# A change to a kernel

A Trainium2 kernel in Tile for eight cores. Each change is traced through the code before it is run; then its result is given, and at the end why.

## The inputs

From the reference program:

~~~python
D_MODEL = 1024
BATCH = 1
SEQ = 1024
DEPTH = 1
CHUNK = 64
HEAD_DIM = 64
SB_HEADS = D_MODEL // 4 // HEAD_DIM
SB_WIDTH = SB_HEADS * HEAD_DIM
SB_BLOCK = 128
LRU_WIDTH = D_MODEL // 2
LRU_BLOCKS = 8
LRU_BLOCK_DIM = LRU_WIDTH // LRU_BLOCKS
LRU_C = 8.0
CONV_WIDTH = 4
SWA_HEADS = D_MODEL // 4 // HEAD_DIM
SWA_KV_HEADS = 2
SWA_GROUP = SWA_HEADS // SWA_KV_HEADS
SWA_WIDTH = SWA_HEADS * HEAD_DIM
SWA_KV_WIDTH = SWA_KV_HEADS * HEAD_DIM
WINDOW = 128
WINDOW_CHUNKS = WINDOW // CHUNK
REL_BUCKETS = 32
REL_MAX_DIST = 128
D_MIX = SB_WIDTH + LRU_WIDTH + SWA_WIDTH
D_IN = 3 * SB_WIDTH + 2 * LRU_WIDTH + SWA_WIDTH + 2 * SWA_KV_WIDTH
D_FF = 4 * D_MODEL
EPS = 1e-6
NEG_INF = -1e30
kernel_name = "hymba_style_sb_rglru_swa_encoder"
_drawn_inputs = setup_float32
def setup_float32(seed: int = 0) -> dict:
    key = jax.random.key(0)
    ks = jax.random.split(key, 20)
    f32 = jnp.float32
    L = DEPTH
    def nrm(k, shape, scale):
        return jax.random.normal(k, shape, f32) * scale
    def gain(k, shape):
        return 1.0 + 0.05 * jax.random.normal(k, shape, f32)
    a0 = jax.random.uniform(ks[10], (L, LRU_WIDTH), f32, 0.9, 0.999)
    return {
        "x": jax.random.normal(ks[0], (BATCH, SEQ, D_MODEL), f32),
        "g_pre_mix": gain(ks[1], (L, D_MODEL)),
        "w_in": nrm(ks[2], (L, D_MODEL, D_IN), D_MODEL ** -0.5),
        "conv_w": nrm(ks[3], (L, CONV_WIDTH, LRU_WIDTH), CONV_WIDTH ** -0.5),
        "conv_b": nrm(ks[4], (L, LRU_WIDTH), 0.01),
        "lru_wa": nrm(ks[5], (L, LRU_BLOCKS, LRU_BLOCK_DIM, LRU_BLOCK_DIM), LRU_BLOCK_DIM ** -0.5),
        "lru_ba": nrm(ks[6], (L, LRU_WIDTH), 0.01),
        "lru_wx": nrm(ks[7], (L, LRU_BLOCKS, LRU_BLOCK_DIM, LRU_BLOCK_DIM), LRU_BLOCK_DIM ** -0.5),
        "lru_bx": nrm(ks[8], (L, LRU_WIDTH), 0.01),
        "lru_lambda": jnp.log(a0) - jnp.log1p(-a0),
        "swa_sinks": nrm(ks[9], (L, SWA_HEADS), 0.5),
        "rel_bias": nrm(ks[11], (REL_BUCKETS, SWA_HEADS), 0.5),
        "g_group": gain(ks[12], (L, D_MIX)),
        "w_out": nrm(ks[13], (L, D_MIX, D_MODEL), D_MIX ** -0.5),
        "g_post_mix": gain(ks[14], (L, D_MODEL)),
        "g_pre_mlp": gain(ks[15], (L, D_MODEL)),
        "w_ff_in": nrm(ks[16], (L, D_MODEL, D_FF), D_MODEL ** -0.5),
        "w_ff_out": nrm(ks[17], (L, D_FF, D_MODEL), D_FF ** -0.5),
        "g_post_mlp": gain(ks[18], (L, D_MODEL)),
    }
def setup_float32(seed=0):
    import zlib
    import numpy as np
    out = dict(_drawn_inputs(seed))
    spreads = {}
    factors = {'lru_ba': 41.591, 'lru_bx': 29.392, 'swa_sinks': 200.0}
    for name, (base, spread) in spreads.items():
        noise = np.random.default_rng([zlib.crc32(name.encode()), seed]).standard_normal(out[name].shape)
        drawn = base * np.exp(spread * noise) if base else spread * noise
        out[name] = __import__('jax').numpy.asarray(drawn.astype(out[name].dtype))
    for name, factor in factors.items():
        out[name] = (out[name] * factor).astype(out[name].dtype)
    return out
def setup_inputs():
    return {k: jnp.asarray(v).astype(jnp.bfloat16) for k, v in setup_float32(0).items()}
~~~

## The kernel

This version passes the check below. Parts that the changes do not touch are left out, as marked.

~~~python
import numpy as np
import ml_dtypes
from concourse import bass, mybir
import concourse.tile as tile
from concourse.libnrt import ArmIdentity
from concourse.kernels.custom_comms.operand import get_peer_info
AF = mybir.ActivationFunctionType
ALU = mybir.AluOpType
AX = mybir.AxisListType
BF = mybir.dt.bfloat16
F32 = mybir.dt.float32
ENG = mybir.EngineType
# ... lines 13 to 28 left out
def _bucket(rel):
# ... lines 30 to 32 left out
    else:
        b = 8 + sum(n >= t for t in (12, 16, 23, 32, 46, 64, 91))
    return b + (16 if rel > 0 else 0)
def _consts():
    bf = ml_dtypes.bfloat16
    ident = np.eye(128, dtype=np.float32)
    q = np.arange(128)[:, None]
    k = np.arange(128)[None, :]
    triT = np.where(q < k, 0.0, NEG).astype(np.float32)
    full = np.full((128, 128), NEG, np.float32)
    none = np.zeros((128, 128), np.float32)
    sbm = [np.concatenate([triT, full], 1), np.concatenate([none, triT], 1)]
    kk = np.arange(256)[None, :]
    lo = np.where(q < 64, 64, 128)
    band = (kk >= lo) & (kk < lo + 128)
    wm = np.where(band, 0.0, NEG).astype(np.float32)
    wm0 = np.where(band & (kk >= 128), 0.0, NEG).astype(np.float32)
    swm = [np.concatenate([wm0, wm], 1), np.concatenate([wm, wm], 1)]
    masks = np.stack([np.concatenate([sbm[i], swm[i]], 1) for i in range(2)])
    onehot = np.zeros((32, 384), np.float32)
    for m in range(384):
        rel = m - 255
        if -127 <= rel <= 63:
            onehot[_bucket(rel), m] = 1.0
    blk = np.zeros((128, 128), np.float32)
    blk[:64, :64] = 1.0 / 256
    blk[64:, 64:] = 1.0 / 256
    ones = np.full((128, 128), 1.0 / 512, np.float32)
    pre = np.full((128, 128), 1.0 / 1024, np.float32)
    ntri = np.where(q >= k, -1.0, 0.0)
    nones = np.full((128, 128), -1.0, np.float32)
    cmat = np.concatenate([ident, blk, ones, pre, ntri, nones], 1)
    return (cmat.astype(bf), masks.astype(bf), onehot.astype(bf))
def kernel(tc, ins, outs):
    nc = tc.nc
    cmat_np, masks_np, onehot_np = _consts()
    cmat_d = nc.inline_tensor(cmat_np, name="c_mat")
    masks_d = nc.inline_tensor(masks_np, name="c_masks")
    oh_d = nc.inline_tensor(onehot_np, name="c_oh")
    toep_d = nc.dram_tensor("toep_scratch", [128, 384], BF)
    groups = [list(range(8))]
    pid = nc.partition_id()
    par = pid % 2
    hd = pid // 2
    xv = ins["x"][0]
    w_in = ins["w_in"][0].rearrange("(k p) f -> p k f", p=128)
    w1v = ins["w_ff_in"][0].rearrange("(k p) f -> p k f", p=128)
    w2v = ins["w_ff_out"][0].rearrange("(k p) f -> p k f", p=128)
    wov = ins["w_out"][0]
    outv = outs[0][0].rearrange("(r p) f -> p r f", p=128)
    gg = ins["g_group"][0]
    mm_ = nc.tensor.matmul
    from contextlib import ExitStack
    with ExitStack() as es:
        es.enter_context(tc.manual_schedule())
        per = es.enter_context(tc.sbuf_pool(name="per", bufs=1))
        pp = es.enter_context(tc.psum_pool(name="pp", bufs=1))
        def ps(name, bank, dt=F32):
            return pp.tile([128, 512 if dt == F32 else 1024], dt, tag=f"p{bank}", name=name)
        w1 = per.tile([128, 8, 4096], BF, name="w1")
        wo = per.tile([128, 8, 1024], BF, name="wo")
        w2a = per.tile([128, 8, 1024], BF, name="w2a")
        xo = per.tile([128, 1024], BF, name="xo")
        gpm = per.tile([128, 1024], BF, name="gpm")
        gpl = per.tile([128, 1024], BF, name="gpl")
        cm = per.tile([128, 768], BF, name="cm")
        ident = cm[:, 0:128]
        blk = cm[:, 128:256]
        on512 = cm[:, 256:384]
# ... lines 102 to 108 stand in the diff
        ggf = per.tile([128, 8], F32, name="ggf")
        ev_ac = per.tile([128, 8, 128], BF, name="ev_ac")
        ev_b = per.tile([128, 4, 128], BF, name="ev_b")
        mine_ac = per.tile([128, 8, 128], BF, name="mine_ac")
        mine_b = per.tile([64, 8, 128], BF, name="mine_b")
        with tc.sbuf_pool(name="pha", bufs=1) as pa:
            xT = pa.tile([128, 8, 1024], BF, name="xT")
            Wk = pa.tile([128, 8, 128], BF, name="Wk")
# ... lines 117 to 127 stand in the diff
            pvf = pa.tile([128, 8], F32, name="pvf")
            sinkb = pa.tile([128, 1], BF, name="sinkb")
            sinkf = pa.tile([128, 1], F32, name="sinkf")
            rb = pa.tile([32, 1], BF, name="rb")
            oh = pa.tile([32, 384], BF, name="oh")
            msk = pa.tile([128, 768], BF, name="msk")
            sbm = msk[:, 0:256]
            swm = msk[:, 256:768].rearrange("p (s f) -> p s f", s=2)
            gw = pa.tile([128, 2, 128], BF, name="gw")
            kT = pa.tile([128, 1152], BF, name="kT")
            vn = pa.tile([128, 9, 128], BF, name="vn")
            qT = pa.tile([128, 512], BF, name="qT")
            rx = pa.tile([128, 515], BF, name="rx")
            rg = pa.tile([128, 512], BF, name="rg")
            nc.scalar.preload_act_table_set("natural_log_exp_and_others")
# ... lines 143 to 148 stand in the diff
                    mm_(d[:, 0:width], lhsT=dmy[:, 0:128], rhs=dmy[:, 0:width], start=True, stop=True)
            def wload(eng, t, c0, off, dyn):
                eng.dma_start(out=t[:, :, c0 : c0 + 64], in_=w_in[:, :, bass.ds(off + dyn * 64, 64)])
# ... lines 152 to 165 stand in the diff
            nc.gpsimd.dma_start(out=prm[0:64, 0:4], in_=ins["conv_w"][0].rearrange("j c -> c j"))
            for i, nm in enumerate(("conv_b", "lru_ba", "lru_bx", "lru_lambda")):
                nc.gpsimd.dma_start(out=prm[0:64, 4 + i : 5 + i], in_=ins[nm].rearrange("o c -> c o"))
            nc.gpsimd.dma_start(out=gw[0:64, 0, 0:64], in_=ins["lru_wa"][0, 0])
            nc.gpsimd.dma_start(out=gw[0:64, 1, 0:64], in_=ins["lru_wx"][0, 0])
            nc.gpsimd.dma_start(out=sinkb[:], in_=ins["swa_sinks"][0:1, :].broadcast_to([128, 1]))
            nc.gpsimd.dma_start(out=msk[:], in_=masks_d[bass.ds(par, 1)].rearrange("o p f -> (o p) f"))
            for half, off in ((0, 768), (1, 0)):
                nc.sync.dma_start(
                    out=wo[64 * half : 64 * half + 64, 0:4, :],
                    in_=wov[off : off + 256, :].rearrange("(h p) n -> p h n", p=64),
                )
            nc.sync.dma_start(out=wo[:, 4:8, :], in_=wov[256:768, :].rearrange("(q c) n -> q c n", c=4))
            nc.sync.dma_start(out=ggp[:, 4:8], in_=gg[256:768].rearrange("(q c) -> q c", c=4))
            for half, off in ((0, 768), (1, 0)):
                nc.sync.dma_start(
                    out=ggp[64 * half : 64 * half + 64, 0:4],
                    in_=gg[off : off + 256].rearrange("(h p) -> p h", p=64),
                )
            nc.sync.dma_start(out=gml[:], in_=ins["g_pre_mlp"][0].rearrange("(k p) -> p k", p=128))
            prev = []
            def bulk(out, in_, after=None):
                d = nc.sync.dma_start(out=out, in_=in_)
                deps = [prev[-2].ins.name] if len(prev) >= 2 else []
                if after is not None:
                    deps.append(after.ins.name)
                for n in deps:
                    tc.add_manual_dep(
                        d.ins, n,
                        mybir.DependencyInfo(mybir.DependencyClass.Sync, mybir.DependencyReason.DATA),
                        reason="pace bulk loads",
                    )
                prev.append(d)
            bulk(xo[:], xv[bass.ds(pid * 128, 128), :])
            bulk(gpm[:], ins["g_post_mix"][0:1, :].broadcast_to([128, 1024]))
            bulk(gpl[:], ins["g_post_mlp"][0:1, :].broadcast_to([128, 1024]))
            pieces = [(w1[:, :, g * 256 : (g + 1) * 256], w1v[:, :, g * 256 : (g + 1) * 256]) for g in range(16)]
            pieces += [(w2a[:, 2 * g : 2 * g + 2, :], w2v[:, 2 * g : 2 * g + 2, :]) for g in range(4)]
            NB = 11
            for p in pieces[:NB]:
                bulk(*p)
            nc.gpsimd.memset(gw[0:64, :, 64:128], 0.0)
            nc.gpsimd.memset(gw[64:128, :, 0:64], 0.0)
            nc.gpsimd.memset(kT[:, 0:128], 0.0)
            nc.gpsimd.memset(vn[:, 0, :], 0.0)
            nc.gpsimd.memset(rx[0:64, 0:3], 0.0)
            nc.gpsimd.memset(mine_ac[:], 0.0)
            def wscale(t):
                for k in range(8):
                    nc.vector.tensor_scalar(t[:, k, :], t[:, k, :], gpref[:, k : k + 1], None, op0=ALU.mult)
            def square(k):
                if k % 2 == 0:
# ... lines 218 to 275 stand in the diff
            tpb = pa.tile([128, 384], BF, name="tpb")
            nc.vector.tensor_copy(tpb[:], tp[:, 0:384])
            bias = pa.tile([128, 256], BF, name="bias")
            skew = bass.AP(tensor=toep_d[:, :].tensor, offset=127, ap=[[383, 128], [1, 256]])
            nc.gpsimd.dma_start(out=toep_d[:, :], in_=tpb[:])
            nc.gpsimd.dma_start(out=bias[:], in_=skew)
            bm = pa.tile([128, 2, 256], BF, name="bm")
            for i in range(2):
# ... lines 284 to 474 stand in the diff
                            lhsT=vn[:, bass.ds(par + 2 * j + b, 1), 0:64].rearrange("p o c -> p (o c)"),
                            rhs=pT[:, 2 * j + b, :], start=b == 0, stop=b == 1)
                macq = mine_ac[:].rearrange("p (j q) t -> p j q t", q=2)
                nc.vector.tensor_copy(macq[0:64, :, bass.ds(par, 1), :].rearrange("p j q t -> p j (q t)"),
                                      osw[0:64, :].rearrange("p (j t) -> p j t", t=128))
                ac_done = nc.scalar.copy(macq[64:128, :, bass.ds(par, 1), :].rearrange("p j q t -> p j (q t)"),
                               osb[64:128, :].rearrange("p (j t) -> p j t", t=128))
                i1 = cc.remote_dma_broadcast_einops(ev_b[:], mine_b[:], remote_sem=r1, rearrange="R (p c) S f -> S (R p) c f", sizes={"c": 4, "p": 16})
# ... lines 483 to 512 stand in the diff
        hb = pb.tile([128, 1024], BF, name="hb")
        uT = pb.tile([128, 8, 128], BF, name="uT")
        for n in range(2):
            c = slice(n * 512, n * 512 + 512)
            jk = pb.tile([128, 512], BF, tag="junk", bufs=2, name=f"jy{n}")
            nc.scalar.activation(jk[:], yps[n][:], AF.Square, accum_out=s1[:, n : n + 1])
            nc.vector.tensor_tensor(t1[:, c], yps[n][:], gpm[:, c], op=ALU.mult)
        nc.vector.tensor_tensor(s1[:, 2:3], s1[:, 0:1], s1[:, 1:2], op=ALU.add)
        nc.scalar.activation(s1[:, 2:3], s1[:, 2:3], AF.Ln, bias=epsT[:, 0:1], scale=1.0 / 1024)
        nc.scalar.activation(s1[:, 2:3], s1[:, 2:3], AF.Exp, scale=-0.5)
        utp = [ps("utp0", 4, BF), ps("utp1", 5, BF)]
        for n in range(2):
            c = slice(n * 512, n * 512 + 512)
            nc.vector.scalar_tensor_tensor(hb[:, c], t1[:, c], s1[:, 2:3], xo[:, c], op0=ALU.mult, op1=ALU.add)
            for k in range(4):
                nc.tensor.transpose(utp[n][:, k * 128 : k * 128 + 128], hb[:, (4 * n + k) * 128 : (4 * n + k) * 128 + 128], ident)
        for k in range(4):
            nc.scalar.activation(uT[:, k, :], utp[0][:, k * 128 : k * 128 + 128], AF.Copy, scale=gmlf[:, k : k + 1])
# ... lines 531 to 537 stand in the diff
            f = ps(f"f{g}", (6, 7, 0, 1)[g % 4])
            for i in range(4):
                ft = g * 4 + i
                for k in range(8):
                    mm_(f[:, i * 128 : i * 128 + 128], lhsT=w1[:, k, ft * 128 : ft * 128 + 128], rhs=uT[:, k, :], start=k == 0, stop=k == 7)
            rl = pb.tile([128, 512], F32, tag="rl", bufs=2, name=f"rl{g}")
            nc.scalar.activation(rl[:], f[:], AF.Relu)
            nc.vector.tensor_tensor(fT[:, 4 * g : 4 * g + 4, :].rearrange("p a t -> p (a t)"), rl[:], rl[:], op=ALU.mult)
            if g == 0:
                for n in range(2):
                    c = slice(n * 512, n * 512 + 512)
                    nc.vector.scalar_tensor_tensor(h1[:, c], t1[:, c], s1[:, 2:3], xo[:, c], op0=ALU.mult, op1=ALU.add)
            if g == 1:
                for n in range(2):
                    c = slice(n * 512, n * 512 + 512)
                    jk = pb.tile([128, 512], BF, tag="junk", bufs=2, name=f"jh{n}")
                    nc.scalar.activation(jk[:], h1[:, c], AF.Square, accum_out=s1[:, 3 + n : 4 + n])
                nc.vector.tensor_tensor(s1[:, 5:6], s1[:, 3:4], s1[:, 4:5], op=ALU.add)
                nc.scalar.activation(s1[:, 5:6], s1[:, 5:6], AF.Ln, bias=epsT[:, 0:1], scale=1.0 / 1024)
                nc.scalar.activation(s1[:, 5:6], s1[:, 5:6], AF.Exp, scale=-1.0)
        t2 = pb.tile([128, 1024], F32, tag="tt", bufs=1, name="t2")
        fin = pb.tile([128, 1024], BF, name="fin")
        for n, (c0, cn) in enumerate(((0, 512), (512, 384), (896, 128))):
            c = slice(c0, c0 + cn)
            y = ps(f"y2{n}", 2 + n)
            for ft in range(32):
                w2, fo = (w2a, ft) if ft < 8 else (w2b, ft - 8)
                mm_(y[:, 0:cn], lhsT=fT[:, ft, :], rhs=w2[:, fo, c], start=ft == 0, stop=ft == 31)
            jk = pb.tile([128, 512], BF, tag="junk", bufs=2, name=f"jz{n}")
            nc.scalar.activation(jk[:, 0:cn], y[:, 0:cn], AF.Square, scale=s1[:, 5:6], accum_out=s2[:, n : n + 1])
            nc.vector.scalar_tensor_tensor(t2[:, c], y[:, 0:cn], s1[:, 5:6], gpl[:, c], op0=ALU.mult, op1=ALU.mult)
            if n == 1:
                nc.vector.tensor_tensor(s2[:, 3:4], s2[:, 0:1], s2[:, 1:2], op=ALU.add)
        nc.vector.tensor_tensor(s2[:, 4:5], s2[:, 2:3], s2[:, 3:4], op=ALU.add)
        nc.scalar.activation(s2[:, 4:5], s2[:, 4:5], AF.Ln, bias=epsT[:, 0:1], scale=1.0 / 1024)
        nc.scalar.activation(s2[:, 4:5], s2[:, 4:5], AF.Exp, scale=-0.5)
        for n in range(2):
            c = slice(n * 512, n * 512 + 512)
# ... lines 576 to 590 stand in the diff
~~~

## The check

Each version is built for the chip and then run in the instruction-level simulator with its race detector on. The run must end, and the outputs must be finite and agree with the reference within bounds. A version can fail by a data race, a semaphore race, a deadlock, NaN or inf, wrong values, a read of memory that it has not written, or a refusal by the build. The simulator fills memory that was never written with NaN and refuses most reads of bytes that still belong to an earlier tile. Tile gives a tile its slot at its first write; tiles of one tag take their slots in the order in which the code first writes them, while other ready work may be reordered; a deadlock over slots is found when the kernel is built. The race detector takes semaphore waits and drains, with what follows from them, as order. Queue order serves between TensorE's matmuls and transposes, except in the row-tile case below; on another engine it does not order a compute instruction's write after an earlier compute instruction's read, whatever the distance. It also counts as data races, when nothing orders them, two engines on one PSUM bank and 32-partition quadrant, reads included; two matmuls from different row tiles of one tiling mode into one bank and quadrant; and two Pool instructions in which different Q7 cores both read or both write the same 16 partitions, the cores being counted from each operand's start partition. A wait on an engine's compute instruction covers its earlier compute instructions. Most reads of SBUF or PSUM bytes last written under another tensor's name are refused, padding included.

## Change 1, to the kernel above

~~~diff
--- before.py
+++ after.py
@@ -102,7 +102,8 @@
         on1k = cm[:, 384:512]
         ntri = cm[:, 512:640]
         nones = cm[:, 640:768]
-        epsT = per.tile([128, 2], F32, name="epsT")
+        dmy = per.tile([128, 512], BF, name="dmy")
+        epsT = per.tile([128, 3], F32, name="epsT")
         gml = per.tile([128, 8], BF, name="gml")
         gmlf = per.tile([128, 8], F32, name="gmlf")
         ggp = per.tile([128, 8], BF, name="ggp")
@@ -117,11 +118,9 @@
             Wr = pa.tile([128, 8, 128], BF, name="Wr")
             Wq = pa.tile([128, 8, 128], BF, name="Wq")
             Wv = pa.tile([128, 8, 128], BF, name="Wv")
-            sq = [pa.tile([128, 1024], BF, tag="sqa", bufs=3, name=f"sq{k}") for k in range(4)]
-            sq += [pa.tile([128, 1024], BF, name=f"sq{k}") for k in range(4, 8)]
-            sqs0 = pa.tile([128, 1024], BF, name="sqs0")
+            sq = [pa.tile([128, 1024], BF, tag="sqa", bufs=4, name=f"sq{k}") for k in range(8)]
+            sqs = [pa.tile([128, 1024], BF, name=f"sqs{i}") for i in range(2)]
             gpref = pa.tile([128, 8], F32, name="gpref")
-            dmy = pa.tile([128, 512], BF, name="dmy")
             rstd = pa.tile([128, 1024], F32, name="rstd")
             gpre = pa.tile([128, 8], BF, name="gpre")
             prm = pa.tile([128, 8], BF, name="prm")
@@ -143,6 +142,7 @@
             nc.vector.memset(dmy[:], 0.0)
             nc.vector.memset(epsT[:, 0:1], EPS)
             nc.vector.memset(epsT[:, 1:2], 1e-18)
+            nc.vector.memset(epsT[:, 2:3], -0.6931471805599453)
             def warm(n, bank, name, width=512):
                 d = ps(name, bank)
                 for _ in range(n):
@@ -152,14 +152,15 @@
             nc.scalar.dma_start(out=gpre[:], in_=ins["g_pre_mix"][0].rearrange("(k p) -> p k", p=128))
             wload(nc.scalar, Wk, 0, 2048, pid // 4)
             wload(nc.scalar, Wk, 64, 256, hd)
-            wload(nc.scalar, Wr, 0, 768, pid)
-            wload(nc.scalar, Wr, 64, 1280, pid)
-            wload(nc.scalar, Wv, 0, 2176, pid // 4)
-            wload(nc.scalar, Wv, 64, 512, hd)
+            wload(nc.scalar, Wq, 0, 1792, hd)
+            wload(nc.scalar, Wq, 64, 0, hd)
+            wload(nc.sync, Wr, 0, 768, pid)
+            wload(nc.sync, Wr, 64, 1280, pid)
             for g in range(4):
                 nc.sync.dma_start_transpose(out=xT[:, 2 * g : 2 * g + 2, :], in_=xv[:, 256 * g : 256 * g + 256])
-            wload(nc.sync, Wq, 0, 1792, hd)
-            wload(nc.sync, Wq, 64, 0, hd)
+                if g == 1:
+                    wload(nc.sync, Wv, 0, 2176, pid // 4)
+                    wload(nc.sync, Wv, 64, 512, hd)
             nc.gpsimd.dma_start(out=cm[:], in_=cmat_d[:, :])
             nc.gpsimd.dma_start(out=rb[:], in_=ins["rel_bias"][:, :])
             nc.gpsimd.dma_start(out=oh[:], in_=oh_d[:, :])
@@ -218,58 +219,64 @@
                     nc.scalar.activation(sq[k][:], xT[:, k, :], AF.Square)
                 else:
                     nc.vector.tensor_tensor(sq[k][:], xT[:, k, :], xT[:, k, :], op=ALU.mult)
-                if k == 1:
-                    nc.vector.tensor_tensor(sqs0[:], sq[0][:], sq[1][:], op=ALU.add)
-                elif 1 < k < 4:
-                    nc.vector.tensor_tensor(sqs0[:], sqs0[:], sq[k][:], op=ALU.add)
+                if k % 4 == 1:
+                    nc.vector.tensor_tensor(sqs[k // 4][:], sq[k - 1][:], sq[k][:], op=ALU.add)
+                elif k % 4 > 1:
+                    nc.vector.tensor_tensor(sqs[k // 4][:], sqs[k // 4][:], sq[k][:], op=ALU.add)
             xq = xT[:].rearrange("p k (j q t) -> p k j q t", q=2, t=128)
             warm(9, 7, "warm0")
             kps = [ps("kps0", 0), ps("kps1", 1)]
             rps = [ps("rps0", 2), ps("rps1", 3)]
-            vps = [ps("vps0", 5), ps("vps1", 6)]
+            qps = ps("qps", 4)
+            vps = [ps("vps0", 5)]
             def proj(dst, w, k):
                 for n in range(2):
                     mm_(dst[n][:], lhsT=w[:, k, :], rhs=xT[:, k, n * 512 : n * 512 + 512], start=k == 0, stop=k == 7)
-            def projv(k):
-                for t in range(8):
-                    mm_(vps[t // 4][:, (t % 4) * 128 : (t % 4) * 128 + 128], lhsT=xT[:, k, t * 128 : t * 128 + 128],
-                        rhs=Wv[:, k, :], start=k == 0 and t % 4 == 0, stop=k == 7, skip_group_check=True)
+            def projq(k):
+                mm_(qps[:], lhsT=Wq[:, k, :], rhs=xq[:, k, :, bass.ds(par, 1), :], start=k == 0, stop=k == 7)
+            def projv(k, h):
+                for t in range(4):
+                    mm_(vps[h][:, t * 128 : t * 128 + 128], lhsT=xT[:, k, (4 * h + t) * 128 : (4 * h + t) * 128 + 128],
+                        rhs=Wv[:, k, :], start=k == 0 and t == 0, stop=k == 7, skip_group_check=True)
             nc.vector.tensor_copy(gpref[:], gpre[:])
+            wscale(Wr)
+            for k in (0, 1):
+                proj(rps, Wr, k)
             wscale(Wk)
             square(0)
             square(1)
-            proj(kps, Wk, 0)
-            proj(kps, Wk, 1)
-            wscale(Wr)
-            proj(rps, Wr, 0)
-            proj(rps, Wr, 1)
+            for k in (0, 1):
+                proj(kps, Wk, k)
+            wscale(Wq)
+            for k in (0, 1):
+                projq(k)
             square(2)
             square(3)
-            proj(kps, Wk, 2)
-            proj(kps, Wk, 3)
-            wscale(Wv)
-            proj(rps, Wr, 2)
-            proj(rps, Wr, 3)
+            for k in (2, 3):
+                proj(rps, Wr, k)
+                proj(kps, Wk, k)
+                projq(k)
             tp = ps("tp", 7)
             mm_(tp[:, 0:384], lhsT=rb[:].broadcast_to([32, 128]), rhs=oh[:], start=True, stop=True)
+            wscale(Wv)
             for k in range(4):
-                projv(k)
+                projv(k, 0)
             sp = pa.tile([128, 4], F32, name="sp")
             nc.vector.tensor_copy(prm[64:128, :], prm[0:64, :])
             nc.vector.tensor_copy(gw[64:128, :, 64:128], gw[0:64, :, 0:64])
             nc.vector.tensor_copy(pvf[:], prm[:])
             nc.vector.tensor_copy(sinkf[:], sinkb[:])
             nb = pa.tile([128, 2], F32, name="nb")
-            nc.vector.tensor_scalar(nb[:], pvf[:, 5:7], -1.0, None, op0=ALU.mult)
+            nc.vector.tensor_scalar(nb[:], pvf[:, 5:7], 0.5, None, op0=ALU.mult)
             lam = pvf[:, 7:8]
             nc.vector.tensor_scalar(sp[:, 0:1], lam, -1.0, None, op0=ALU.mult)
             nc.vector.tensor_tensor(sp[:, 1:2], lam, sp[:, 0:1], op=ALU.max)
             nc.scalar.activation(sp[:, 2:3], sp[:, 1:2], AF.Exp, scale=-1.0)
             nc.scalar.activation(sp[:, 2:3], sp[:, 2:3], AF.Ln, bias=1.0)
             nc.vector.scalar_tensor_tensor(sp[:, 3:4], sp[:, 0:1], 0.0, sp[:, 2:3], op0=ALU.max, op1=ALU.add)
-            c8 = pa.tile([128, 2], F32, name="c8")
-            nc.vector.tensor_scalar(c8[:, 0:1], sp[:, 3:4], -8.0, None, op0=ALU.mult)
-            nc.vector.tensor_scalar(c8[:, 1:2], sp[:, 3:4], 8.0, None, op0=ALU.mult)
+            c4 = pa.tile([128, 2], F32, name="c4")
+            nc.vector.tensor_scalar(c4[:, 0:1], sp[:, 3:4], -4.0, None, op0=ALU.mult)
+            nc.vector.tensor_scalar(c4[:, 1:2], sp[:, 3:4], 4.0, None, op0=ALU.mult)
             diag = pa.tile([128, 4, 128], BF, name="diag")
             for j in range(4):
                 nc.gpsimd.tensor_scalar(diag[:, j, :], ident, pvf[:, j : j + 1], None, op0=ALU.mult)
@@ -284,191 +291,185 @@
                 nc.gpsimd.tensor_tensor(bm[:, i, :], swm[:, i, :], bias[:], op=ALU.add)
             for k in (4, 5):
                 square(k)
+                proj(rps, Wr, k)
+                proj(kps, Wk, k)
+                projq(k)
             for k in (4, 5):
-                proj(kps, Wk, k)
-                proj(rps, Wr, k)
-                projv(k)
+                projv(k, 0)
             square(6)
             square(7)
-            wscale(Wq)
             for k in (6, 7):
                 proj(rps, Wr, k)
-            proj(kps, Wk, 6)
-            ss = [ps("ss0", 7), ps("ss1", 4)]
-            stt_ = [sqs0] + sq[4:8]
+            for k in (6, 7):
+                projq(k)
+            ss = [ps("ss0", 7), ps("ss1", 6)]
             for n in range(2):
                 c = slice(n * 512, n * 512 + 512)
-                for i, t in enumerate(stt_):
-                    mm_(ss[n][:], lhsT=on1k, rhs=t[:, c], start=i == 0, stop=i == 4)
+                for i in range(2):
+                    mm_(ss[n][:], lhsT=on1k, rhs=sqs[i][:, c], start=i == 0, stop=i == 1)
                 nc.scalar.activation(rstd[:, c], ss[n][:], AF.Ln, bias=epsT[:, 0:1])
                 nc.scalar.activation(rstd[:, c], rstd[:, c], AF.Exp, scale=-0.5)
-            proj(kps, Wk, 7)
+            for k in (6, 7):
+                proj(kps, Wk, k)
             rcol = pa.tile([128, 8], F32, name="rcol")
             ssc = ps("ssc", 7)
             for t in range(8):
-                for i, u_ in enumerate(stt_):
-                    mm_(ssc[:, t : t + 1], lhsT=u_[:, t * 128 : t * 128 + 128], rhs=on1k[:, 0:1], start=i == 0, stop=i == 4)
+                for i in range(2):
+                    mm_(ssc[:, t : t + 1], lhsT=sqs[i][:, t * 128 : t * 128 + 128], rhs=on1k[:, 0:1], start=i == 0, stop=i == 1)
             nc.scalar.activation(rcol[:], ssc[:, 0:8], AF.Ln, bias=epsT[:, 0:1])
             nc.scalar.activation(rcol[:], rcol[:], AF.Exp, scale=-0.5)
-            nc.scalar.preload_act_table_set("softplus")
-            qps = ps("qps", 4)
-            for k in range(8):
-                mm_(qps[:], lhsT=Wq[:, k, :], rhs=xq[:, k, :, bass.ds(par, 1), :], start=k == 0, stop=k == 7)
+            nc.scalar.preload_act_table_set("exp_and_others")
             nc.vector.tensor_tensor(rx[0:64, 3:515], rps[0][0:64, :], rstd[0:64, 0:512], op=ALU.mult)
             nc.vector.tensor_tensor(rx[64:128, 3:515], rps[1][0:64, :], rstd[0:64, 512:1024], op=ALU.mult)
             nc.vector.tensor_copy(rx[64:128, 0:3], rx[0:64, 512:515])
+            for k in (6, 7):
+                projv(k, 0)
             xcp = ps("xcp", 7)
             for j in range(4):
                 mm_(xcp[:], lhsT=diag[:, j, :], rhs=rx[:, j : j + 512], start=j == 0, stop=j == 3)
-            projv(6)
-            projv(7)
+            nc.vector.tensor_tensor(rg[0:64, :], rps[0][64:128, :], rstd[64:128, 0:512], op=ALU.mult)
+            nc.vector.tensor_tensor(rg[64:128, :], rps[1][64:128, :], rstd[64:128, 512:1024], op=ALU.mult)
             for t in range(4):
                 nc.scalar.activation(vn[:, 1 + t, :], vps[0][:, t * 128 : t * 128 + 128], AF.Copy, scale=rcol[:, t : t + 1])
+            xc = pa.tile([128, 512], BF, name="xc")
+            nc.vector.tensor_scalar(xc[:], xcp[:], pvf[:, 4:5], None, op0=ALU.add)
+            vps.append(ps("vps1", 6))
+            gr = ps("gr", 5)
+            gi = ps("gi", 7)
+            for k in range(3):
+                projv(k, 1)
+            mm_(gr[:], lhsT=gw[:, 0, :], rhs=xc[:], start=True, stop=True)
+            mm_(gi[:], lhsT=gw[:, 1, :], rhs=xc[:], start=True, stop=True)
+            for k in range(3, 8):
+                projv(k, 1)
             rq = rstd[:].rearrange("p (j q t) -> p j q t", q=2, t=128)
             nc.vector.tensor_tensor(kT[:, 640:1152], kps[1][:], rstd[:, 512:1024], op=ALU.mult)
-            xc = pa.tile([128, 512], BF, name="xc")
-            nc.vector.tensor_scalar(xc[:], xcp[:], pvf[:, 4:5], None, op0=ALU.add)
             nc.vector.scalar_tensor_tensor(
                 qT[:].rearrange("p (j t) -> p j t", t=128), qps[:].rearrange("p (j t) -> p j t", t=128), 0.125,
                 rq[:, :, bass.ds(par, 1), :].rearrange("p j q t -> p j (q t)"), op0=ALU.mult, op1=ALU.mult)
-            nc.vector.tensor_tensor(rg[0:64, :], rps[0][64:128, :], rstd[64:128, 0:512], op=ALU.mult)
-            nc.vector.tensor_tensor(rg[64:128, :], rps[1][64:128, :], rstd[64:128, 512:1024], op=ALU.mult)
             nc.vector.tensor_tensor(kT[:, 128:640], kps[0][:], rstd[:, 0:512], op=ALU.mult)
-            nc.vector.tensor_tensor(
-                vn[:, 5:9, :], vps[1][:].rearrange("p (t c) -> p t c", c=128),
-                rcol[:, 4:8].unsqueeze(2).broadcast_to([128, 4, 128]), op=ALU.mult)
             ge = pa.tile([128, 512], F32, name="ge")
             nc.gpsimd.tensor_tensor(ge[:], rg[:], rg[:], op=ALU.mult)
             nc.gpsimd.tensor_scalar(ge[:], ge[:], 0.044715, 1.0, op0=ALU.mult, op1=ALU.add)
             nc.gpsimd.tensor_tensor(ge[:], ge[:], rg[:], op=ALU.mult)
+            rr = pa.tile([128, 512], F32, name="rr")
+            ig = pa.tile([128, 512], F32, name="ig")
+            th = pa.tile([128, 512], F32, name="th")
+            av = pa.tile([128, 512], F32, name="av")
+            mm = pa.tile([128, 512], F32, name="mm")
+            nc.scalar.activation(rr[:], gr[:], AF.Tanh, scale=0.5, bias=nb[:, 0:1])
+            nc.scalar.activation(ig[:], gi[:], AF.Tanh, scale=0.5, bias=nb[:, 1:2])
+            nc.scalar.activation(th[:], rr[:], AF.Tanh, scale=c4[:, 1:2], bias=c4[:, 1:2])
+            nc.scalar.activation(av[:], rr[:], AF.Exp, scale=c4[:, 0:1], bias=c4[:, 0:1])
+            nc.scalar.activation(mm[:], av[:], AF.Square)
+            nc.scalar.activation(ge[:], ge[:], AF.Tanh, scale=0.7978845608028654)
+            nc.scalar.preload_act_table_set("softplus")
             Lt = pa.tile([128, 2560], BF, name="Lt")
             Et = pa.tile([128, 2560], BF, name="Et")
-            OFF = (0, 512, 1024, 1408, 1792, 2048, 2304, 2432)
+            OFF = (0, 512, 1024, 1536, 2048, 2304, 1920, 1408)
             NQ = (512, 512, 384, 384, 256, 256, 128, 128)
-            GRP = ((0,), (1,), (2,), (3,), (4, 5), (6, 7))
-            def scores(o, b, split):
-                j0 = b // 2
-                kb = kT[64:128, 128 + b * 128 : 256 + b * 128]
-                if split:
+            GRP = ((0,), (1,), (2, 7), (3, 6), (4, 5))
+            BANK = (0, 1, 2, 3, 4)
+            zb = {}
+            def softplus(g):
+                bs = GRP[g]
+                z = ps(f"z{g}", BANK[g])
+                n = 0
+                for b in bs:
+                    o = z[:, n : n + NQ[b]]
+                    zb[b] = o
+                    j0 = b // 2
+                    kb = kT[64:128, 128 + b * 128 : 256 + b * 128]
                     mm_(o[:, 0:128], lhsT=kb, rhs=qT[64:128, j0 * 128 : j0 * 128 + 128], start=True, stop=False)
                     mm_(o[:, 0:128], lhsT=ident, rhs=sbm[:, (b % 2) * 128 : (b % 2) * 128 + 128], start=False, stop=True)
                     if NQ[b] > 128:
                         mm_(o[:, 128 : NQ[b]], lhsT=kb, rhs=qT[64:128, j0 * 128 + 128 : 512], start=True, stop=True)
-                else:
-                    mm_(o[:, 0 : NQ[b]], lhsT=kb, rhs=qT[64:128, j0 * 128 : 512], start=True, stop=False, skip_group_check=True)
-                    mm_(o[:, 0:128], lhsT=ident, rhs=sbm[:, (b % 2) * 128 : (b % 2) * 128 + 128], start=False, stop=False, skip_group_check=True)
-            def softplus(g, bank):
+                    n += NQ[b]
+                zb[bs] = z[:, 0:n]
+                nc.scalar.activation(Lt[:, OFF[bs[0]] : OFF[bs[0]] + n], z[:, 0:n], AF.Softplus)
+            def L(b, c0=0, c1=None):
+                return Lt[:, OFF[b] + c0 : OFF[b] + (NQ[b] if c1 is None else c1)]
+            def weights(b):
+                o, j0 = zb[b], b // 2
+                if j0 < 3:
+                    mm_(o[:, 128 : NQ[b]], lhsT=nones, rhs=R[j0], start=False, stop=False, skip_group_check=True)
+                if b % 2 == 0:
+                    mm_(o, lhsT=nones, rhs=L(b + 1), start=False, stop=False, skip_group_check=True)
+                mm_(o, lhsT=ntri, rhs=L(b), start=False, stop=True, skip_group_check=True)
+            def expw(g):
                 bs = GRP[g]
-                z = ps(f"z{g}", bank)
-                n = 0
-                for b in bs:
-                    scores(z[:, n : n + NQ[b]], b, True)
-                    n += NQ[b]
-                nc.scalar.activation(Lt[:, OFF[bs[0]] : OFF[bs[0]] + n], z[:, 0:n], AF.Softplus)
-            def weights(g, bank):
-                bs = GRP[g]
-                e = ps(f"e{g}", bank)
-                n = 0
-                for b in bs:
-                    o = e[:, n : n + NQ[b]]
-                    scores(o, b, False)
-                    for b2 in range(7, b, -1):
-                        d = 128 * (b2 // 2 - b // 2)
-                        mm_(o[:, d : NQ[b]], lhsT=nones, rhs=Lt[:, OFF[b2] : OFF[b2] + NQ[b2]], start=False, stop=False, skip_group_check=True)
-                    mm_(o, lhsT=ntri, rhs=Lt[:, OFF[b] : OFF[b] + NQ[b]], start=False, stop=True, skip_group_check=True)
-                    n += NQ[b]
-                def finish():
-                    nc.scalar.activation(Et[:, OFF[bs[0]] : OFF[bs[0]] + n], e[:, 0:n], AF.Exp)
-                return finish
-            rr = pa.tile([128, 512], F32, name="rr")
-            ig = pa.tile([128, 512], F32, name="ig")
-            softplus(5, 4)
-            softplus(4, 1)
-            gr = ps("gr", 5)
-            gi = ps("gi", 7)
-            mm_(gr[:], lhsT=gw[:, 0, :], rhs=xc[:], start=True, stop=True)
-            mm_(gi[:], lhsT=gw[:, 1, :], rhs=xc[:], start=True, stop=True)
-            nc.scalar.activation(rr[:], gr[:], AF.Softplus, scale=-1.0, bias=nb[:, 0:1])
-            nc.scalar.activation(ig[:], gi[:], AF.Softplus, scale=-1.0, bias=nb[:, 1:2])
-            softplus(3, 2)
-            softplus(2, 3)
-            ewt = {}
-            ewt[5] = weights(5, 1)
-            softplus(1, 0)
-            ewt[4] = weights(4, 5)
-            softplus(0, 4)
-            nc.scalar.activation(ge[:], ge[:], AF.Softplus, scale=-1.5957691216057308)
-            nc.scalar.preload_act_table_set("exp_and_others")
-            ewt[3] = weights(3, 7)
-            ewt[2] = weights(2, 2)
-            sc = [ps("sc0", 6), ps("sc1", 4)]
+                n = sum(NQ[b] for b in bs)
+                nc.scalar.activation(Et[:, OFF[bs[0]] : OFF[bs[0]] + n], zb[bs], AF.Exp)
+            for g in (4, 3, 2, 1, 0):
+                softplus(g)
+            nc.scalar.preload_act_table_set("natural_log_exp_and_others")
+            nc.vector.tensor_tensor(
+                vn[:, 5:9, :], vps[1][:].rearrange("p (t c) -> p t c", c=128),
+                rcol[:, 4:8].unsqueeze(2).broadcast_to([128, 4, 128]), op=ALU.mult)
+            nc.vector.scalar_tensor_tensor(mm[:], mm[:], 1.0, th[:], op0=ALU.add, op1=ALU.mult)
+            nc.vector.scalar_tensor_tensor(ig[:], ig[:], 1.0, xc[:], op0=ALU.add, op1=ALU.mult)
+            Rt = pa.tile([128, 768], BF, name="Rt")
+            R = [Rt[:, 0:384], Rt[:, 384:640], Rt[:, 640:768]]
+            nc.vector.tensor_tensor(R[1], L(4), L(5), op=ALU.add)
+            nc.vector.tensor_tensor(R[2], L(6), L(7), op=ALU.add)
+            nc.vector.tensor_tensor(R[0], L(2), L(3), op=ALU.add)
+            nc.vector.tensor_tensor(R[1][:, 128:256], R[1][:, 128:256], R[2], op=ALU.add)
+            nc.vector.tensor_tensor(R[0][:, 128:384], R[0][:, 128:384], R[1], op=ALU.add)
+            R = [R[0], R[1], R[2]]
+            nc.vector.scalar_tensor_tensor(rg[:], ge[:], 1.0, rg[:], op0=ALU.add, op1=ALU.mult)
+            sc = [ps("sc0", 5), ps("sc1", 7)]
             for j in range(4):
                 o = sc[j // 2][:, (j % 2) * 256 : (j % 2) * 256 + 256]
                 mm_(o, lhsT=qT[0:64, j * 128 : j * 128 + 128], rhs=kT[0:64, bass.ds(par * 128 + j * 256, 256)], start=True, stop=False)
                 mm_(o, lhsT=ident, rhs=bm[:, 0 if j == 0 else 1, :], start=False, stop=True)
-            ewt[1] = weights(1, 3)
-            ewt[0] = weights(0, 0)
+            for b in (4, 5, 6, 7, 3, 2, 1, 0):
+                weights(b)
             st = pa.tile([128, 6, 4], F32, name="st")
             for i in range(2):
                 nc.vector.tensor_reduce(st[:, 0, 2 * i : 2 * i + 2], sc[i][:].rearrange("p (j c) -> p j c", c=256), axis=AX.X, op=ALU.max)
             nc.vector.tensor_scalar(st[:, 1, :], st[:, 0, :], sinkf[:, 0:1], -1.0, op0=ALU.max, op1=ALU.mult)
             nc.vector.tensor_copy(ggf[:], ggp[:])
             nc.vector.tensor_copy(gmlf[:], gml[:])
-            for c in range(8):
+            def woscale(c):
                 nc.vector.tensor_scalar(wo[:, c, :], wo[:, c, :], ggf[:, c : c + 1], None, op0=ALU.mult)
             with tc.collective(replica_groups=groups, shared_outs=[ev_ac[:], ev_b[:]], sems=2) as cc:
                 r0, r1 = cc.sems
-                th = pa.tile([128, 512], F32, name="th")
-                av = pa.tile([128, 512], F32, name="av")
-                mm = pa.tile([128, 512], F32, name="mm")
-                nc.scalar.activation(rr[:], rr[:], AF.Exp, scale=-1.0)
-                nc.scalar.activation(th[:], rr[:], AF.Tanh, scale=c8[:, 1:2])
-                nc.scalar.preload_act_table_set("natural_log_exp_and_others")
-                nc.scalar.activation(av[:], rr[:], AF.Exp, scale=c8[:, 0:1])
-                nc.scalar.activation(mm[:], av[:], AF.Square)
-                nc.vector.scalar_tensor_tensor(mm[:], mm[:], 1.0, th[:], op0=ALU.add, op1=ALU.mult)
-                nc.scalar.activation(ig[:], ig[:], AF.Exp, scale=-1.0)
-                nc.gpsimd.tensor_tensor(ig[:], ig[:], xc[:], op=ALU.mult)
                 nc.scalar.activation(mm[:], mm[:], AF.Ln, bias=epsT[:, 1:2])
-                nc.scalar.activation(mm[:], mm[:], AF.Exp, scale=0.5)
+                nc.scalar.activation(mm[:], mm[:], AF.Exp, scale=0.5, bias=epsT[:, 2:3])
                 nc.vector.tensor_tensor(mm[:], mm[:], ig[:], op=ALU.mult)
                 pe = pa.tile([128, 4, 256], BF, name="pe")
                 for j in range(4):
                     nc.scalar.activation(pe[:, j, :], sc[j // 2][:, (j % 2) * 256 : (j % 2) * 256 + 256], AF.Exp,
                                          bias=st[:, 1, j : j + 1], accum_out=st[:, 2, j : j + 1])
                 nc.scalar.activation(st[:, 3, :], st[:, 1, :], AF.Exp, bias=sinkf[:, 0:1])
-                for g in (5, 4):
-                    ewt[g]()
-                nc.scalar.activation(ge[:], ge[:], AF.Exp, scale=-1.0)
-                nc.gpsimd.tensor_tensor(rg[:], ge[:], rg[:], op=ALU.mult)
-                for g in (3, 2, 1, 0):
-                    ewt[g]()
+                for g in (4, 3, 2, 1, 0):
+                    expw(g)
                 hs = pa.tile([128, 512], F32, name="hs")
                 h0 = pa.tile([128, 1], F32, name="h0")
                 mbf = mine_b[:].rearrange("p s t -> p (s t)")
                 nc.vector.tensor_tensor_scan(hs[0:64], av[0:64], mm[0:64], 0.0, op0=ALU.mult, op1=ALU.add)
                 nc.vector.tensor_copy(h0[64:128, :], hs[0:64, 511:512])
-                nc.gpsimd.tensor_tensor(mbf[:, 0:512], hs[0:64], rg[0:64], op=ALU.mult)
                 nc.vector.tensor_tensor(st[:, 4, :], st[:, 2, :], st[:, 3, :], op=ALU.add)
                 nc.vector.reciprocal(st[:, 5, :], st[:, 4, :])
                 for j in range(4):
                     nc.vector.tensor_scalar(pe[:, j, :], pe[:, j, :], st[:, 5, j : j + 1], None, op0=ALU.mult)
                 nc.vector.tensor_tensor_scan(hs[64:128], av[64:128], mm[64:128], h0[64:128, 0:1], op0=ALU.mult, op1=ALU.add)
-                mb_done = nc.vector.tensor_tensor(mbf[:, 512:1024], hs[64:128], rg[64:128], op=ALU.mult)
-                osb = ps("osb", 1)
+                nc.vector.scalar_tensor_tensor(mbf[:, 0:512], hs[0:64], 0.5, rg[0:64], op0=ALU.mult, op1=ALU.mult)
+                nc.vector.scalar_tensor_tensor(mbf[:, 512:1024], hs[64:128], 0.5, rg[64:128], op0=ALU.mult, op1=ALU.mult)
+                osb = ps("osb", 6)
                 def pv(b, start, stop):
                     j0 = b // 2
                     mm_(osb[64:128, j0 * 128 : 512], lhsT=vn[:, 1 + b, 64:128], rhs=Et[:, OFF[b] : OFF[b] + NQ[b]],
                         start=start, stop=stop, skip_group_check=True)
-                ptp = ps("ptp", 6, BF)
+                ptp = ps("ptp", 5, BF)
                 pT = pa.tile([128, 8, 128], BF, name="pT")
                 for b in range(8):
                     nc.tensor.transpose(ptp[:, b * 128 : b * 128 + 128], pe[:, b // 2, (b % 2) * 128 : (b % 2) * 128 + 128], ident)
                 nc.vector.tensor_copy(pT[:], ptp[:].rearrange("p (b t) -> p b t", t=128))
                 mm_(osb[64:128, :], lhsT=dmy[:, 0:64], rhs=dmy[:], start=True, stop=False, skip_group_check=True)
-                for b in range(7, -1, -1):
+                for b in (4, 5, 3, 6, 2, 7, 1, 0):
                     pv(b, False, b == 0)
-                osw = ps("osw", 4)
+                osw = ps("osw", 7)
                 for j in range(4):
                     for b in range(2):
                         mm_(osw[0:64, j * 128 : j * 128 + 128],
@@ -483,30 +484,36 @@
                 i0 = cc.remote_dma_broadcast_einops(ev_ac[:], mine_ac[:], remote_sem=r0, rearrange="R p S f -> S p R f")
                 cc.wait_inc(r1, i1, acquire=[ev_b[:]])
                 cc.wait_inc(r0, i0, acquire=[ev_ac[:]])
+                for c in (4, 5, 6, 7, 0, 1, 2, 3):
+                    woscale(c)
+                warm(10, 5, "warm1")
         pb = es.enter_context(tc.sbuf_pool(name="phb", bufs=1, reuse_waits="tile"))
         w2b = pb.tile([128, 24, 1024], BF, name="w2b")
-        for i, p in enumerate(pieces[NB:]):
-            bulk(*p, after=ac_done if i == 0 else None)
-        for g in range(12):
-            bulk(w2b[:, 2 * g : 2 * g + 2, :], w2v[:, 8 + 2 * g : 10 + 2 * g, :])
-        gath = pb.tile([128, 8, 1024], BF, name="gath")
+        gath = [pb.tile([128, 8, 512], BF, name=f"gath{i}") for i in range(2)]
         mx = pb.tile([128, 8, 128], BF, name="mx")
         sqm = pb.tile([128, 8, 128], BF, name="sqm")
         rg2 = pb.tile([128, 2, 128], F32, name="rg2")
         eva = ev_ac[:].rearrange("p (h q) t -> p h q t", q=2)[:, :, bass.ds(par, 1), :].rearrange("p h q t -> p h (q t)")
         yps = [ps("y0", 2), ps("y1", 3)]
-        for g, src, m, bank in ((1, ev_b[:], on512, 1), (0, eva, blk, 0)):
-            nc.vector.tensor_tensor(sqm[:, 4 * g : 4 * g + 4, :], src, src, op=ALU.mult)
+        grp = ((1, ev_b[:], on512, 1), (0, eva, blk, 0))
+        for g, src, m, bank in grp:
+            d = nc.vector.tensor_tensor(sqm[:, 4 * g : 4 * g + 4, :], src, src, op=ALU.mult)
             sg = ps(f"sg{g}", bank)
             for c in range(4):
                 mm_(sg[:, 0:128], lhsT=m, rhs=sqm[:, (0, 4)[g] + c, :], start=c == 0, stop=c == 3)
             nc.scalar.activation(rg2[:, g, :], sg[:, 0:128], AF.Ln, bias=epsT[:, 0:1])
             nc.scalar.activation(rg2[:, g, :], rg2[:, g, :], AF.Exp, scale=-0.5)
             nc.vector.tensor_tensor(mx[:, 4 * g : 4 * g + 4, :], src, rg2[:, g : g + 1, :].broadcast_to([128, 4, 128]), op=ALU.mult)
+        for g, src, m, bank in grp:
             for n in range(2):
                 for c in range(4):
                     mm_(yps[n][:], lhsT=mx[:, 4 * g + c, :], rhs=wo[:, 4 * g + c, n * 512 : n * 512 + 512],
                         start=g == 1 and c == 0, stop=g == 0 and c == 3)
+        warm(9, 6, "warm2")
+        for i, p in enumerate(pieces[NB:]):
+            bulk(*p, after=d if i == 0 else None)
+        for g in range(12):
+            bulk(w2b[:, 2 * g : 2 * g + 2, :], w2v[:, 8 + 2 * g : 10 + 2 * g, :])
         t1 = pb.tile([128, 1024], F32, tag="tt", bufs=1, name="t1")
         s1 = pb.tile([128, 8], F32, name="s1")
         h1 = pb.tile([128, 1024], F32, name="h1")
@@ -531,7 +538,8 @@
         nc.vector.tensor_tensor(
             uT[:, 4:8, :], utp[1][:, 0:512].rearrange("p (k t) -> p k t", t=128),
             gmlf[:, 4:8].unsqueeze(2).broadcast_to([128, 4, 128]), op=ALU.mult)
-        nc.gpsimd.memset(gath[:].rearrange("p r f -> p (r f)").bitcast(F32), 0.0)
+        for i in range(2):
+            nc.gpsimd.memset(gath[i][:].rearrange("p r f -> p (r f)").bitcast(F32), 0.0)
         fT = pb.tile([128, 32, 128], BF, name="fT")
         s2 = pb.tile([128, 8], F32, name="s2")
         for g in range(8):
@@ -576,15 +584,18 @@
             nc.vector.scalar_tensor_tensor(fin[:, c], t2[:, c], s2[:, 4:5], h1[:, c], op0=ALU.mult, op1=ALU.add)
         arms = [ArmIdentity(i, n=512) for i in range(512)]
         by = {(a.node_id_4, a.logical): a for a in arms}
-        with tc.collective(replica_groups=groups, shared_outs=[gath[:]], sems=1) as cc:
-            (recv,) = cc.sems
+        with tc.collective(replica_groups=groups, shared_outs=[g[:] for g in gath], sems=2) as cc:
+            recv = cc.sems
             for arm in tc.SwitchCoreId(engines=[ENG.Pool], n=512):
                 me = arm.logical % 8
                 base = arm.logical - me
                 to = get_peer_info(arm.pa, by[(arm.node_id_4, base)].pa)
-                cc.remote_dma(gath[:, me, :], fin[:], remote_sem=recv, pid=to.peer_pid,
-                              routing_id=to.peer_routing_id, dma_engine_mask=to.peer_dma_mask)
+                for i in range(2):
+                    cc.remote_dma(gath[i][:, me, :], fin[:, i * 512 : i * 512 + 512], remote_sem=recv[i], pid=to.peer_pid,
+                                  routing_id=to.peer_routing_id, dma_engine_mask=to.peer_dma_mask)
                 if me == 0:
                     n = sum(bin(get_peer_info(by[(arm.node_id_4, base + i)].pa, arm.pa).peer_dma_mask).count("1") for i in range(8))
-                    cc.wait_inc(recv, n, acquire=[gath[:]])
-        nc.sync.dma_start(out=outv, in_=gath[:])
+                    for i in range(2):
+                        cc.wait_inc(recv[i], n, acquire=[gath[i][:]])
+        for i in range(2):
+            nc.sync.dma_start(out=outv[:, :, i * 512 : i * 512 + 512], in_=gath[i][:])
~~~

### Trace

1. The hunks in order.
- `dmy` moves from `pa` to `per`; `epsT` grows to three columns.
- `sq` becomes one tag with four slots for eight tiles; `sqs0` becomes two `sqs` tiles.
- `epsT[:, 2:3]` gets ln 0.5.
- Weight loads change queue and order (Wq on scalar, Wr and Wv on sync).
- Projections are reordered: `qps` goes early into bank 4, `vps1` comes later in bank 6, `ss1` moves to bank 6, and `nb`, `c4` replace the sigmoid constants.
- The gates become Tanh. `scores` is removed: each `z{g}` now lives in bank g and serves both the Softplus and the later weights. `R` holds suffix sums, and `OFF`, `GRP` are new.
- In the collective, the exponentials read `zb`; `osb` moves to bank 6, `ptp` to 5, `osw` to 7; `woscale` and `warm1` are added.
- After it, `gath` is split in two, the late bulk loads move, and `warm2` uses bank 6.
- The final gather uses two semaphores and two DMAs.

2. `dmy` and `epsT`. Does a read of `dmy` after `pa` closes meet freed bytes? `warm(9, 6, "warm2")` runs after `pa`, but `dmy = per.tile(...)` now belongs to the outer pool and `nc.vector.memset(dmy[:], 0.0)` fills it. The new column is filled by the memset of `epsT[:, 2:3]` before the Exp that uses it as bias. Closed.

3. `sq` slots. `sq[0..3]` take the four slots. `sq[4]` takes the slot of `sq[0]`, whose one reader is the add at k=1, `sqs[0] = sq[0] + sq[1]`. `sq[5]` follows `sq[1]`, read by the same add; `sq[6]` and `sq[7]` follow `sq[2]` and `sq[3]`, read by the adds at k=2 and k=3. Those adds are issued before `square(4)`, so no wait points forward. `sqs[1]` is first written at k=5 from `sq[4]` and `sq[5]`. The `ss` sums use `sqs[0]` and `sqs[1]`, each complete by `square(7)`. No cycle.

4. Loads. `wload` covers both halves of each of Wk, Wq, Wr and Wv, with offsets unchanged. The transposes still all go on sync, so a single stream transposes. `wscale(Wr)`, `wscale(Wk)`, `wscale(Wq)` and `wscale(Wv)` each precede the first matmul with that weight. Every projection has k=0..7 once: `rps` 0,1 then 2,3 then 4,5 then 6,7; `kps` and `qps` likewise; `vps[0]` 0..3, 4,5, 6,7; `vps[1]` 0..2, 3..7. Only the first matmul of each `vps` bank has `start`, as `k == 0 and t == 0`.

5. PSUM tags.
- Bank 7: warm0, tp, ss0, ssc, xcp, gi, sc1, osw, and later f1 and f5. Each has its reader issued before the next first write: `tpb`, rstd's Ln, rcol's Ln, `xc`, `ig`, then the exponentials into `pe`.
- Bank 5: vps0, gr, sc0, ptp, warm1, and later utp1. The `vn[:, 1 + t, :]` copies read vps0 before gr, `rr` reads gr, and `pe` reads sc0 before ptp.
- Bank 6: ss1, vps1, osb, warm2, and later f0 and f4.
- Banks 0 to 4 pass from kps, rps and qps to z0..z4. The reads into `kT`, `rx`, `rg` and `qT` come earlier in the text. No reader waits on a later tile, so no slot cycle appears.

6. Gate arithmetic. sigmoid(x) = 0.5(1 + tanh(x/2)). `nb` is half the bias and `scale=0.5`, so `rr` is the tanh. Then `av = exp(-4·sp·rr - 4·sp)`, which is exp(-8·sp·sigmoid), and `th = tanh(4·sp·(1 + rr))`. (1 + a²)·th equals 1 - a². The Ln and Exp with bias ln 0.5 give half the root, matching `ig = (1 + t)·xc`. The GELU takes its 0.5 in the `mbf` products. The values agree with the former form.

7. `OFF` and `R`. Spans: b0 0–512, b1 512–1024, b2 1024–1408, b7 1408–1536, b3 1536–1920, b6 1920–2048, b4 2048–2304, b5 2304–2560. Each group is contiguous and matches its order in z. `R[0]` is L2+L3 plus `R[1]` shifted by 128; `R[1]` is L4+L5 plus `R[2]`. The suffix sums are right.

8. Accumulation in z. After Softplus reads the scores, `weights` adds to them with `start=False`. Are the written bits still set on all columns? Take g=0, b=0, bank 0:
- `mm_(o[:, 0:128], ... start=True, stop=False)` clears the bank's bits and sets columns 0–127.
- The ident matmul adds the mask there.
- `mm_(o[:, 128 : NQ[b]], ... start=True, stop=True)` is a second `start` in the same bank. The Trainium skill's PSUM page states that such a matmul clears the bits, not the data, over the whole 2 KiB bank on the quadrants written. Bits for 0–127 are now clear and those for 128–511 set.

Softplus still reads correct data, since the data stays. ScalarE leaves the bits alone.

9. Then `weights(0)`: `mm_(o[:, 128 : NQ[b]], lhsT=nones, rhs=R[0], start=False...)` adds properly. `mm_(o, lhsT=nones, rhs=L(1), start=False...)` adds on 128–511 but overwrites 0–127, where the bit is clear. The diagonal block's score and its mask vanish. The ntri matmul then adds to that remainder.

10. Middle case, g=2, `(2, 7)`. b=2 fills 0–383; b=7 then issues `start=True` at 384–511 and clears everything before it. In `weights(2)` the R[1] matmul overwrites 128–383 and the L(3) matmul overwrites 0–127: all of block 2's scores are lost. b=7 keeps its own, because NQ is 128 and no later start comes. g=4, `(4, 5)`: b=5's second start, at 384–511, clears the rest, so block 4 is lost whole and block 5 keeps only its last 128 columns. The removed `scores(..., split=False)` used one `start` per block and finished each block's additions before the next block's start.

11. Does anything restore the bits or reject the build? `skip_group_check=True` silences group checks on these matmuls and changes no bits. No other matmul writes banks 0–4 between Softplus and `weights`. The exponents left are minus sums of softplus values, so `Et` is finite and at most about 1. With the mask gone, the diagonal blocks also give weight to forbidden pairs. No NaN arises there.

12. The rest. `gath` halves are each zeroed, received and acquired on their own semaphore, and `fin` halves fit `[128, 512]`. The late bulk loads depend on `d`, the second `sqm` multiply. `woscale` covers eight blocks before `yps` uses them. `warm1` and `warm2` write banks whose readers are earlier. Nothing fails here.

13. Weighing. No race, cycle or illegal operand was found. The bit clearing in steps 8 to 10 follows on every schedule, since TensorE runs these matmuls in program order. It corrupts the stick-breaking heads, a quarter of the mixed channels, which are then normalised and projected. The forecast is a run that ends with finite but wrong outputs.

Verdict before the run: it gives wrong values (chance of passing: 5 in 100).

### Result

The version was refused by the build.

~~~text
ValueError: Not enough space for pool "phb" with 97.0625 kb per partition, max_allocated=0 in MemoryType.SB. There was 96.1875 kb per partition left
Pool allocated at kernel.py:549
~~~

## Trying a fix

The message gives pool "phb" 97.0625 kb and says 96.1875 kb were left: 0.875 kb too few. Its tiles sum to 97 kb plus `s1` and `s2` at 32 bytes each; splitting `gath` keeps 16 kb. Moving `dmy` into `per` takes 1 kb that stays held, so 97.1875 kb shrank to 96.1875. At least 0.875 kb must go. `warm2` needs `dmy` at full width after `pa` closes, whereas the `junk` outputs are never read and only ScalarE writes them; one slot frees 1 kb. All three tile lines need it. The values fault of steps 8 to 10 stands behind the refusal: `softplus(g)` must clear each bank only once, so only its first matmul keeps `start`; later blocks overwrite columns whose bits are clear.

~~~diff
--- before.py
+++ after.py
@@ -381,8 +381,8 @@
                     j0 = b // 2
                     kb = kT[64:128, 128 + b * 128 : 256 + b * 128]
-                    mm_(o[:, 0:128], lhsT=kb, rhs=qT[64:128, j0 * 128 : j0 * 128 + 128], start=True, stop=False)
-                    mm_(o[:, 0:128], lhsT=ident, rhs=sbm[:, (b % 2) * 128 : (b % 2) * 128 + 128], start=False, stop=True)
+                    mm_(o[:, 0:128], lhsT=kb, rhs=qT[64:128, j0 * 128 : j0 * 128 + 128], start=n == 0, stop=False, skip_group_check=True)
+                    mm_(o[:, 0:128], lhsT=ident, rhs=sbm[:, (b % 2) * 128 : (b % 2) * 128 + 128], start=False, stop=True, skip_group_check=True)
                     if NQ[b] > 128:
-                        mm_(o[:, 128 : NQ[b]], lhsT=kb, rhs=qT[64:128, j0 * 128 + 128 : 512], start=True, stop=True)
+                        mm_(o[:, 128 : NQ[b]], lhsT=kb, rhs=qT[64:128, j0 * 128 + 128 : 512], start=False, stop=True, skip_group_check=True)
                     n += NQ[b]
                 zb[bs] = z[:, 0:n]
@@ -522,5 +522,5 @@
         for n in range(2):
             c = slice(n * 512, n * 512 + 512)
-            jk = pb.tile([128, 512], BF, tag="junk", bufs=2, name=f"jy{n}")
+            jk = pb.tile([128, 512], BF, tag="junk", bufs=1, name=f"jy{n}")
             nc.scalar.activation(jk[:], yps[n][:], AF.Square, accum_out=s1[:, n : n + 1])
             nc.vector.tensor_tensor(t1[:, c], yps[n][:], gpm[:, c], op=ALU.mult)
@@ -559,5 +559,5 @@
                 for n in range(2):
                     c = slice(n * 512, n * 512 + 512)
-                    jk = pb.tile([128, 512], BF, tag="junk", bufs=2, name=f"jh{n}")
+                    jk = pb.tile([128, 512], BF, tag="junk", bufs=1, name=f"jh{n}")
                     nc.scalar.activation(jk[:], h1[:, c], AF.Square, accum_out=s1[:, 3 + n : 4 + n])
                 nc.vector.tensor_tensor(s1[:, 5:6], s1[:, 3:4], s1[:, 4:5], op=ALU.add)
@@ -572,5 +572,5 @@
                 w2, fo = (w2a, ft) if ft < 8 else (w2b, ft - 8)
                 mm_(y[:, 0:cn], lhsT=fT[:, ft, :], rhs=w2[:, fo, c], start=ft == 0, stop=ft == 31)
-            jk = pb.tile([128, 512], BF, tag="junk", bufs=2, name=f"jz{n}")
+            jk = pb.tile([128, 512], BF, tag="junk", bufs=1, name=f"jz{n}")
             nc.scalar.activation(jk[:, 0:cn], y[:, 0:cn], AF.Square, scale=s1[:, 5:6], accum_out=s2[:, n : n + 1])
             nc.vector.scalar_tensor_tensor(t2[:, c], y[:, 0:cn], s1[:, 5:6], gpl[:, c], op0=ALU.mult, op1=ALU.mult)
~~~

"phb" comes to 96.0625 kb against 96.1875, so 0.125 kb remains. Reusing one `junk` slot adds only waits between ScalarE instructions that already run in order, hence no slot cycle. In banks 0 to 4 every score column keeps its written bit until `weights` adds to it, as the diagonal terms need. The flags follow the pattern of `projv`. The remaining risk is a further fault in the rewrite, such as a race around the collectives. Chance of passing: 72 in 100.

The patched version passed the check.

The pass confirms that `phb` now fits. The patched version was not run on a chip. The patch cures the shortage; it gives up the second `junk` slot and leaves 128 bytes spare. The `start` hunk was never run alone: the pass shows that the new flags are accepted, not that the old ones gave wrong values.

## Why change 1 failed

What decides is the sum of the pools that are open at once: `phb` must fit beside `per`, and `per` stays open to the end. Before the change `dmy` lay in `pa`, which closes before `phb` opens, so its bytes were free again and 128 bytes were to spare.

The second fault, which the build stopped short of, rests on the `first_mm` rule that step 8 cites. Before the change each block's weights were built whole, with one `start` and all their additions, before the next block's `start`.

On a chip. The build refuses this version, so no program exists and nothing reaches a chip.

The trace in hindsight. Step 2 went wrong. It closed the move of `dmy` on lifetime alone ("belongs to the outer pool") and did not ask about room. Step 12 checked the zeroing and semaphores of the `gath` halves and the width of the `fin` halves, not the bytes of `phb`, so its "Nothing fails here" was wrong. Step 11 asked what could reject the build and did not consider the room in SBUF. Step 13's forecast of a run that ends was therefore false as well. No step added up a pool.

The printed code allowed it: `per` comes to about 111.66 KiB (`w1` 64, `wo` and `w2a` 32, `xo`, `gpm`, `gpl` 6, `cm` 1.5, `dmy` 1, the `ev_` and `mine_` tiles 7, five small tiles). With `phb` that is about 208.72, against the roughly 208 that the Trainium skill's SBUF page gives as usable; before the move it was about 207.72. The message sets the limit a little lower than 208: its 96.1875 left beside these 111.66 gives about 207.84, which is the 128 bytes over the old sum.

The patched version does not have the fault of steps 8 to 10, since only the first matmul in each of banks 0 to 4 has `start`, and each later column's first write finds its bit clear and overwrites.

To carry over. When a tile moves from a pool that closes to one that stays open, add up the outer pool and the pool opened later against the roughly 208 KiB usable per partition. Even 1 KiB decides when the old margin was 128 bytes.
